# A change to a kernel

A Trainium2 kernel in Tile for eight cores. Each change is traced through the code before it is run; then its result is given, and at the end why.

## The inputs

From the reference program:

~~~python
D_MODEL = 2048
BATCH = 1
SEQ = 512
DEPTH = 1
HEAD_DIM = 128
D_MIX = D_MODEL
GLA_HEADS = D_MIX // 2 // HEAD_DIM
GLA_DK = HEAD_DIM // 2
GLA_DV = HEAD_DIM
GLA_RANK = 16
GLA_TAU = 16.0
GLA_CHUNK = 64
FOX_HEADS = D_MIX // 4 // HEAD_DIM
FOX_BLOCK = 128
MEM_HEADS = 4
MEM_TOKENS = 256
N_OUT_HEADS = GLA_HEADS + FOX_HEADS + MEM_HEADS
D_FF = 4 * D_MODEL
EPS = 1e-6
kernel_name = "hymba_gla_fox_memory_layer"
_drawn_inputs = setup_float32
def setup_float32(seed: int = 0) -> dict:
    key = jax.random.key(0)
    ks = jax.random.split(key, 20)
    n = jax.random.normal
    d_in = sum(_in_widths())
    return {
        "x": n(ks[0], (BATCH, SEQ, D_MODEL), jnp.float32),
        "mem": n(ks[1], (BATCH, MEM_TOKENS, D_MODEL), jnp.float32),
        "attn_norm_g": 1.0 + 0.02 * n(ks[2], (D_MODEL,), jnp.float32),
        "w_in": n(ks[3], (D_MODEL, d_in), jnp.float32) * D_MODEL ** -0.5,
        "gla_a_w2": n(ks[4], (GLA_RANK, GLA_HEADS * GLA_DK), jnp.float32) * GLA_RANK ** -0.5,
        "gla_a_b": 0.5 * n(ks[5], (GLA_HEADS * GLA_DK,), jnp.float32),
        "fox_f_b": 3.0 + 0.5 * n(ks[6], (FOX_HEADS,), jnp.float32),
        "fox_q_norm_g": 1.0 + 0.02 * n(ks[7], (HEAD_DIM,), jnp.float32),
        "fox_k_norm_g": 1.0 + 0.02 * n(ks[8], (HEAD_DIM,), jnp.float32),
        "mem_norm_g": 1.0 + 0.02 * n(ks[9], (D_MODEL,), jnp.float32),
        "w_mem_kv": n(ks[10], (D_MODEL, 2 * MEM_HEADS * HEAD_DIM), jnp.float32) * D_MODEL ** -0.5,
        "mem_q_norm_g": 1.0 + 0.02 * n(ks[11], (HEAD_DIM,), jnp.float32),
        "mem_k_norm_g": 1.0 + 0.02 * n(ks[12], (HEAD_DIM,), jnp.float32),
        "out_norm_g": 1.0 + 0.02 * n(ks[13], (N_OUT_HEADS * HEAD_DIM,), jnp.float32),
        "w_out": n(ks[14], (N_OUT_HEADS * HEAD_DIM, D_MODEL), jnp.float32) * (N_OUT_HEADS * HEAD_DIM) ** -0.5,
        "mlp_norm_g": 1.0 + 0.02 * n(ks[15], (D_MODEL,), jnp.float32),
        "w_up": n(ks[16], (D_MODEL, D_FF), jnp.float32) * D_MODEL ** -0.5,
        "w_down": n(ks[17], (D_FF, D_MODEL), jnp.float32) * D_FF ** -0.5,
    }
def setup_float32(seed=0):
    import zlib
    import numpy as np
    out = dict(_drawn_inputs(seed))
    spreads = {}
    factors = {'attn_norm_g': 2.889,
     'fox_q_norm_g': 8.0,
     'fox_k_norm_g': 8.0,
     'mem_norm_g': 7.567,
     'mem_q_norm_g': 8.0,
     'mem_k_norm_g': 8.0,
     'out_norm_g': 5.206,
     'mlp_norm_g': 9.009}
    for name, (base, spread) in spreads.items():
        noise = np.random.default_rng([zlib.crc32(name.encode()), seed]).standard_normal(out[name].shape)
        drawn = base * np.exp(spread * noise) if base else spread * noise
        out[name] = __import__('jax').numpy.asarray(drawn.astype(out[name].dtype))
    for name, factor in factors.items():
        out[name] = (out[name] * factor).astype(out[name].dtype)
    return out
def setup_inputs():
    return {k: jnp.asarray(v).astype(jnp.bfloat16) for k, v in setup_float32(0).items()}
~~~

## The kernel

This version passes the check below.

~~~python
import numpy as np
import concourse.bass as bass
from concourse import mybir
BF = mybir.dt.bfloat16
F32 = mybir.dt.float32
U8 = mybir.dt.uint8
AF = mybir.ActivationFunctionType
ALU = mybir.AluOpType
AX = mybir.AxisListType
GROUP = [list(range(8))]
EPS = 1e-6
NEG = -1.0e30
def input_shard_spec():
    eight = ("core_a", "core_b", "hbm")
    return {"w_up": (None, eight), "w_down": (None, eight)}
def _tables():
    flags = np.zeros((8, 2), np.float32)
    thr = np.zeros((8, 512), np.float32)
    for c in range(8):
        fox = c < 4
        flags[c] = [float(fox), float(not fox)]
        thr[c] = np.arange(512) if fox else 255.0
    return flags, thr
def kernel(tc, ins, outs):
    import ml_dtypes
    nc = tc.nc
    bf16 = ml_dtypes.bfloat16
    out = outs[0]
    x = ins["x"][0]
    mem = ins["mem"][0]
    w_in = ins["w_in"].rearrange("(k p) c -> p k c", p=128)
    w_mkv = ins["w_mem_kv"].rearrange("(k p) c -> p k c", p=128)
    w_out = ins["w_out"].rearrange("(k p) c -> p k c", p=128)
    w_up = ins["w_up"].rearrange("(k p) c -> p k c", p=128)
    w_dn = ins["w_down"].rearrange("(r f p) c -> p f r c", p=128, r=8)
    flags_np, thr_np = _tables()
    per_core = np.zeros((8, 128, 6), np.float32)
    per_core[:, :, 0:2] = flags_np[:, None, :]
    per_core[:, :, 2:6] = thr_np.reshape(8, 4, 128).transpose(0, 2, 1)
    per_core_d = nc.inline_tensor(per_core, name="hy_core")
    ident_d = nc.inline_tensor(np.eye(128, dtype=np.float32).astype(bf16), name="hy_ident")
    tri_np = (np.arange(128)[:, None] <= np.arange(128)[None, :]).astype(np.float32)
    band_np = tri_np.astype(bf16)
    band_d = nc.inline_tensor(band_np, name="hy_band")
    jj, ii = np.meshgrid(np.arange(128), np.arange(128), indexing="ij")
    keep_np = ((jj // 32 == ii // 32) & (jj <= ii)).astype(np.uint8)
    keep_d = nc.inline_tensor(keep_np, name="hy_keep")
    pid = nc.sync.partition_id()
    pid_pool = nc.gpsimd.partition_id()
    is_mem = pid // 4
    import contextlib
    with contextlib.ExitStack() as st:
        cst = st.enter_context(tc.sbuf_pool(name="cst", bufs=1))
        big = st.enter_context(tc.sbuf_pool(name="big", bufs=1))
        wk = st.enter_context(tc.sbuf_pool(name="wk", bufs=1))
        ps = st.enter_context(tc.psum_pool(name="ps", bufs=6))
        pst = st.enter_context(tc.psum_pool(name="pst", bufs=2))
        def psum(shape, dt=F32, name="mm"):
            return ps.tile(shape, dt, name=name, tag="mm")
        def psum_t(shape, dt=BF, name="tr"):
            return pst.tile(shape, dt, name=name, tag="tr")
        nc.scalar.preload_act_table_set("natural_log_exp_and_others")
        st.enter_context(tc.manual_schedule(engines={mybir.EngineType.PE, mybir.EngineType.SP}))
        wz = wk.tile([128, 512], BF, name="wz", tag="sq")
        nc.vector.memset(wz[:], 0.0)
        pw = psum([128, 512], name="pw")
        def warm(n, pw):
            for _ in range(n):
                nc.tensor.matmul(pw[:], lhsT=wz[:, 0:128], rhs=wz[:], start=True, stop=True)
        warm(4, pw)
        pid_pe = nc.tensor.partition_id()
        koff = (pid_pe // 4) * 512
        warm(4, pw)
        def col(dst, start, n):
            nc.sync.dma_start(out=dst, in_=w_in[:, :, bass.ds(start, n)])
        def unit(name, shape, dt=BF, tag=None):
            return big.tile(shape, dt, name=name, tag=tag or name)
        grow = cst.tile([32, 128], BF, name="grow")
        ident = cst.tile([128, 128], BF, name="ident")
        w2 = cst.tile([16, 128], BF, name="w2")
        ab = cst.tile([128, 1], BF, name="ab")
        for hh in range(2):
            nc.gpsimd.dma_start(out=w2[:, hh * 64:hh * 64 + 64], in_=ins["gla_a_w2"][:, bass.ds(pid_pool * 64, 64)])
            nc.gpsimd.dma_start(out=ab[hh * 64:hh * 64 + 64, :], in_=ins["gla_a_b"][bass.ds(pid_pool * 64, 64)].unsqueeze(1))
        pcore = cst.tile([128, 6], F32, name="pcore")
        nc.gpsimd.dma_start(out=pcore[:], in_=per_core_d[bass.ds(pid_pool, 1), :, :].rearrange("o p c -> (o p) c"))
        fb4 = cst.tile([128, 1], BF, name="fb4")
        nc.gpsimd.dma_start(out=fb4[:], in_=ins["fox_f_b"][bass.ds(pid_pool % 4, 1)].unsqueeze(1).to_broadcast([128, 1]))
        band = cst.tile([128, 128], BF, name="band")
        keep = cst.tile([128, 128], U8, name="keep")
        xr01, xr23, mr01 = [unit(n, [128, 2, 2048]) for n in ("xr01", "xr23", "mr01")]
        xr = [xr01[:, 0], xr01[:, 1], xr23[:, 0], xr23[:, 1]]
        mr = [mr01[:, 0], mr01[:, 1]]
        wp = [unit(f"wp{i}", [128, 2, 16, 128]) for i in range(3)]
        wqk, wq_, wk_, wv_, wgg, wgf = [wp[i // 2][:, i % 2] for i in range(6)]
        wv3 = unit("wv3", [128, 16, 146])
        nc.sync.dma_start(out=xr[0], in_=x[0:128, :])
        nc.sync.dma_start(out=ident[:], in_=ident_d[:, :])
        nc.sync.dma_start(out=grow[0:16, :], in_=ins["attn_norm_g"].rearrange("(k p) -> k p", p=128))
        nc.sync.dma_start(out=grow[16:32, :], in_=ins["mem_norm_g"].rearrange("(k p) -> k p", p=128))
        for b in range(1, 3):
            nc.sync.dma_start(out=xr[b], in_=x[b * 128:(b + 1) * 128, :])
        for kk in range(2):
            nc.sync.dma_start(out=xr[3][:, kk * 1024:(kk + 1) * 1024], in_=x[384:512, kk * 1024:(kk + 1) * 1024])
        for k in (0, 4, 8, 12):
            for i in range(2):
                nc.sync.dma_start(out=wqk[:, k:k + 4, i * 64:i * 64 + 64], in_=w_in[:, k:k + 4, bass.ds(pid * 64 + i * 512, 64)])
        for k in (0, 8):
            nc.sync.dma_start(out=wq_[:, k:k + 8, :], in_=w_in[:, k:k + 8, bass.ds(3088 + pid * 128 + is_mem * 1540, 128)])
        col(wv3[:, :, 128:144], 3072, 16)
        col(wv3[:, :, 144:145], 5136 + (pid % 4), 1)
        for k in (0, 8):
            nc.sync.dma_start(out=wv3[:, k:k + 8, 0:128], in_=w_in[:, k:k + 8, bass.ds(1024 + pid * 128, 128)])
        flags, thr = pcore[:, 0:2], pcore[:, 2:6]
        for b in range(2):
            nc.sync.dma_start(out=mr[b], in_=mem[b * 128:(b + 1) * 128, :])
        hg4 = cst.tile([128, 4], BF, name="hg4")
        for i, n in enumerate(["fox_q_norm_g", "mem_q_norm_g", "fox_k_norm_g", "mem_k_norm_g"]):
            nc.sync.dma_start(out=hg4[:, i:i + 1], in_=ins[n][:].unsqueeze(1))
        with tc.If(pid < 4) as cmp:
            for k in (0, 8):
                nc.sync.dma_start(out=wk_[:, k:k + 8, :], in_=w_in[:, k:k + 8, bass.ds(3600 + pid * 128, 128)])
            col(wv_, 4112 + pid * 128, 128)
        with cmp.Else():
            for k in (0, 8):
                nc.sync.dma_start(out=wk_[:, k:k + 8, :], in_=w_mkv[:, k:k + 8, bass.ds((pid % 4) * 128, 128)])
            nc.sync.dma_start(out=wv_, in_=w_mkv[:, :, bass.ds(512 + (pid % 4) * 128, 128)])
        nc.sync.dma_start(out=band[:], in_=band_d[:, :])
        nc.sync.dma_start(out=keep[:], in_=keep_d[:, :])
        gout = cst.tile([128, 256], BF, name="gout")
        og_g = ins["out_norm_g"]
        nc.sync.dma_start(out=gout[:, 0:128], in_=og_g[bass.ds(pid * 128, 128)].unsqueeze(0).to_broadcast([128, 128]))
        nc.sync.dma_start(out=gout[:, 128:256], in_=og_g[bass.ds(1024 + pid * 128, 128)].unsqueeze(0).to_broadcast([128, 128]))
        col(wgg, 2048 + pid * 128, 128)
        col(wgf, 4624 + pid * 128 + is_mem * 516, 128)
        wo = unit("wo", [128, 16, 256])
        for kb in range(0, 16, 8):
            nc.sync.dma_start(out=wo[:, kb:kb + 8, :], in_=w_out[:, kb:kb + 8, bass.ds(pid * 256, 256)])
        xow = cst.tile([128, 4, 256], BF, name="xow")
        nc.sync.dma_start(out=xow[:], in_=x.rearrange("(b p) d -> p b d", p=128)[:, :, bass.ds(pid * 256, 256)])
        gmc = cst.tile([128, 2], BF, name="gmc")
        for i in range(2):
            nc.sync.dma_start(out=gmc[:, i:i + 1], in_=ins["mlp_norm_g"][bass.ds(pid * 256 + i * 128, 128)].unsqueeze(1))
        wu = unit("wu", [128, 16, 1024])
        for k in [2 * r + i for i in range(2) for r in range(8)][:13]:
            nc.sync.dma_start(out=wu[:, k, :], in_=w_up[:, k, :])
        identf = cst.tile([128, 128], F32, name="identf")
        eps = cst.tile([128, 1], F32, name="eps")
        nc.vector.memset(eps[:], EPS)
        onesb = cst.tile([128, 128], BF, name="onesb")
        nc.vector.memset(onesb[:], 1.0)
        xT = big.tile([128, 16, 1024], BF, name="xT")
        A = cst.tile([128, 4, 128], BF, name="A")
        iot = cst.tile([128, 512], F32, name="iot")
        nc.gpsimd.iota(iot[:], pattern=[[1, 512]], base=0, channel_multiplier=0,
                       allow_small_or_imprecise_dtypes=True)
        rst = cst.tile([128, 8, 64], F32, name="rst")
        nc.gpsimd.memset(rst[:], 1.0)
        nc.gpsimd.memset(rst[:, :, 0:1], 0.0)
        u45 = unit("u45", [128, 2048], F32, "wd3")
        Crow = u45[:, 1536:2048]
        bias = [u45[:, 0:256], u45[:, 256:512], u45[:, 512:896], u45[:, 896:1408]]
        NB = [256, 256, 384, 512]
        for b in range(4):
            nc.gpsimd.tensor_scalar(out=bias[b], in0=iot[:, 0:NB[b]], scalar1=thr[:, b:b + 1], scalar2=NEG, op0=ALU.is_gt, op1=ALU.mult)
        gT = cst.tile([128, 32], F32, name="gT")
        pg = psum_t([128, 32], BF, "pg")
        nc.tensor.transpose(pg[:], grow[:], ident[0:32, 0:32])
        nc.vector.tensor_copy(gT[:], pg[:])
        nc.vector.tensor_copy(identf[:], ident[:])
        ss = cst.tile([128, 8], F32, name="ss")
        junk = wk.tile([128, 2048], BF, name="junk", tag="PT")
        def transposed(src, kk, bank):
            pt = bank([128, 8, 128], BF)
            for k8 in range(8):
                k = kk * 8 + k8
                nc.tensor.transpose(pt[:, k8, :], src[:, k * 128:(k + 1) * 128], ident[:])
            return pt
        def gained(pt, c0, g0, kk, eng, lo=0, hi=8):
            if eng == "v":
                nc.vector.tensor_tensor(
                    out=xT[:, kk * 8 + lo:kk * 8 + hi, c0:c0 + 128], in0=pt[:, lo:hi],
                    in1=gT[:, g0 + kk * 8 + lo:g0 + kk * 8 + hi].unsqueeze(2).to_broadcast([128, hi - lo, 128]), op=ALU.mult)
            else:
                for k8 in range(lo, hi):
                    k = kk * 8 + k8
                    nc.scalar.activation(out=xT[:, k, c0:c0 + 128], in_=pt[:, k8, :], func=AF.Copy,
                                         scale=gT[:, g0 + k:g0 + k + 1])
        def transpose_half(src, c0, g0, kk, eng, bank=psum_t):
            gained(transposed(src, kk, bank), c0, g0, kk, eng)
        def rsqrt_mean(dst, src, d):
            nc.scalar.activation(out=dst, in_=src, func=AF.Ln, scale=1.0 / d, bias=eps[0:src.shape[0], :])
            nc.scalar.activation(out=dst, in_=dst, func=AF.Exp, scale=-0.5)
        def proj(p, w, moving, k0=0, k1=16):
            for k in range(k0, k1):
                nc.tensor.matmul(p[:], lhsT=w[:, k, :], rhs=moving(k), start=(k == 0), stop=(k == 15))
        xmov = lambda k: xT[:, k, 0:512]
        smov = lambda k: xT[:, k, bass.ds(koff, 512)]
        def m_block(b, kk, eng):
            transpose_half(mr[b], 512 + b * 128, 16, kk, eng, psum)
        def square(src, col, eng):
            if eng == "s":
                nc.scalar.activation(out=junk[:], in_=src, func=AF.Square, accum_out=ss[:, col:col + 1])
            else:
                nc.vector.scalar_tensor_tensor(out=junkv[:], in0=src, scalar=1.0, in1=src, op0=ALU.mult, op1=ALU.mult,
                                               accum_out=ss[:, col:col + 1])
        gab = cst.tile([128, 4, 16], BF, name="gab")
        ffc_t = cst.tile([128, 4], F32, name="ffc")
        ffc = ffc_t[:]
        vg = cst.tile([128, 4, 128], BF, name="vg")
        rx = cst.tile([128, 4], F32, name="rx")
        def gv_mm(p, b, k0, k1):
            for k in range(k0, k1):
                nc.tensor.matmul(p[:], lhsT=xT[:, k, b * 128:(b + 1) * 128], rhs=wv3[:, k, 0:145],
                                 start=(k == 0), stop=(k == 15))
        def gv_block(b, p=None):
            if p is None:
                p = psum([128, 145])
                gv_mm(p, b, 0, 8)
            gv_mm(p, b, 8, 16)
            nc.vector.tensor_scalar(out=gab[:, b, :], in0=p[:, 128:144], scalar1=rx[:, b:b + 1], scalar2=None, op0=ALU.mult)
            nc.vector.tensor_scalar(out=ffc_t[:, b:b + 1], in0=p[:, 144:145], scalar1=rx[:, b:b + 1], scalar2=None, op0=ALU.mult)
            nc.scalar.activation(out=vg[:, b, :], in_=p[:, 0:128], func=AF.Copy, scale=rx[:, b:b + 1])
        gq = cst.tile([128, 2], F32, name="gq")
        g2 = cst.tile([128, 2], F32, name="g2")
        for i in range(2):
            nc.gpsimd.tensor_scalar(out=gq[:, i:i + 1], in0=hg4[:, 2 * i:2 * i + 1], scalar1=flags[:, 0:1], scalar2=None, op0=ALU.mult)
            nc.gpsimd.tensor_scalar(out=g2[:, i:i + 1], in0=hg4[:, 2 * i + 1:2 * i + 2], scalar1=flags[:, 1:2], scalar2=None, op0=ALU.mult)
        nc.gpsimd.tensor_tensor(out=gq[:], in0=gq[:], in1=g2[:], op=ALU.add)
        nc.gpsimd.tensor_scalar(out=gq[:, 0:1], in0=gq[:, 0:1], scalar1=128.0 ** -0.5, scalar2=None, op0=ALU.mult)
        abf = cst.tile([128, 1], F32, name="abf")
        nc.gpsimd.tensor_copy(abf[:], ab[:])
        fbf = cst.tile([128, 1], F32, name="fbf")
        nc.gpsimd.tensor_copy(fbf[:], fb4[:])
        qsc = cst.tile([128, 1], F32, name="qsc")
        nc.gpsimd.memset(qsc[0:64, :], 0.125)
        nc.gpsimd.memset(qsc[64:128, :], 1.0)
        sgn = cst.tile([128, 1], F32, name="sgn")
        nc.gpsimd.memset(sgn[0:64, :], 1.0 / 16.0)
        nc.gpsimd.memset(sgn[64:128, :], -1.0 / 16.0)
        Bl = cst.tile([128, 8], F32, name="Bl")
        nc.gpsimd.memset(Bl[0:64, :], 0.0)
        nc.gpsimd.memset(ss[:, 6:8], 0.0)
        kt = cst.tile([64, 2, 8, 2, 32], BF, name="kt")
        nc.gpsimd.memset(kt[:, 1, :, 1, :], 0.0)
        kh = cst.tile([128, 4, 2, 64], BF, name="kh")
        nc.gpsimd.memset(kh[:], 0.0)
        ae = cst.tile([128, 2, 4], F32, name="ae")
        aeb = cst.tile([128, 2, 4, 128], BF, name="aeb")
        u23 = unit("u23", [128, 4, 512], F32, "xr23")
        u01 = unit("u01", [128, 4, 512], F32, "xr01")
        def norm_floor(i, src):
            nc.gpsimd.tensor_scalar(out=ae[:, i, :], in0=src, scalar1=EPS / 16.0, scalar2=128.0 * EPS * EPS, op0=ALU.mult, op1=ALU.add)
            nc.gpsimd.tensor_copy(aeb[:, i], ae[:, i, :].unsqueeze(2).to_broadcast([128, 4, 128]))
        def raw_square(p, tag):
            sq = wk.tile([128, 512], BF, name="sq", tag=tag)
            nc.scalar.activation(out=sq[:], in_=p[:], func=AF.Square)
            return sq
        def raw_norm_sum(sq, i):
            p2 = psum([128, 512])
            nc.tensor.matmul(p2[:], lhsT=onesb[:], rhs=sq[:], start=True, stop=False)
            for b in range(4):
                nc.tensor.matmul(p2[:, b * 128:(b + 1) * 128], lhsT=aeb[:, i, b, :], rhs=ident[:], start=False, stop=(b == 3))
            return p2
        def scaled(p, g, rr, name):
            qn = cst.tile([128, 512], BF, name=name)
            nc.vector.scalar_tensor_tensor(out=qn[:], in0=p[:], scalar=g, in1=rr[:], op0=ALU.mult, op1=ALU.mult)
            return qn
        with tc.manual_schedule(engines={mybir.EngineType.DVE, mybir.EngineType.Activation}):
            transpose_half(xr[0], 0, 0, 0, "v", psum)
            pair = [psum([128, 4, 256], BF, "pair") for _ in range(2)]
            for b in range(2):
                for k8 in range(8):
                    nc.tensor.transpose(pair[k8 // 4][:, k8 % 4, b * 128:b * 128 + 128], xr[b][:, 1024 + k8 * 128:1152 + k8 * 128], ident[:])
                if b == 0:
                    transpose_half(xr[1], 128, 0, 0, "v", psum)
            for k8 in range(8):
                nc.scalar.activation(out=xT[:, 8 + k8, 0:256], in_=pair[k8 // 4][:, k8 % 4, :], func=AF.Copy,
                                     scale=gT[:, 8 + k8:9 + k8])
            transpose_half(xr[2], 256, 0, 0, "v", psum)
            late2 = transposed(xr[2], 1, psum)
            last0 = transposed(xr[3], 0, psum)
            gained(last0, 384, 0, 0, "v", 0, 4)
            gained(late2, 256, 0, 1, "v", 0, 4)
            gained(last0, 384, 0, 0, "s", 4, 8)
            gained(late2, 256, 0, 1, "s", 4, 8)
            transpose_half(xr[3], 384, 0, 1, "v", psum)
            nc.gpsimd.memset(xT[:, :, 768:1024], 0.0)
            nc.gpsimd.memset(A[:], 0.0)
            junkv = unit("junkv", [128, 2048], BF, "oA0")
            for b in range(4):
                square(xr[b], b, "ssvv"[b])
            rsqrt_mean(rx[:], ss[:, 0:4], 2048)
            norm_floor(0, ss[:, 0:4])
            pqk = psum([128, 512])
            warm(1, pqk)
            proj(pqk, wqk, xmov)
            pq = psum_t([128, 512], F32, "pq")
            proj(pq, wq_, xmov, 0, 8)
            proj(pq, wq_, xmov, 8, 16)
            sqq = raw_square(pq, "sq")
            rb = wk.tile([128, 4, 128], F32, name="rb")
            nc.vector.tensor_copy(rb[:], rx[:].unsqueeze(2).to_broadcast([128, 4, 128]))
            pr = psum([128, 512])
            for b in range(4):
                nc.tensor.transpose(pr[:, b * 128:(b + 1) * 128], rb[:, b, :], identf[:])
            Rx = cst.tile([128, 512], F32, name="Rx")
            nc.scalar.copy(Rx[:], pr[:])
            QK = u23[:, 0]
            nc.vector.scalar_tensor_tensor(out=QK, in0=pqk[:], scalar=qsc[:], in1=Rx[:], op0=ALU.mult, op1=ALU.mult)
            pg2 = [psum([128, 145]) for _ in range(2)]
            for b in range(2):
                gv_mm(pg2[b], b, 0, 8)
            gv_block(0, pg2[0])
            square(mr[0], 4, "s")
            gv_block(1, pg2[1])
            square(mr[1], 5, "s")
            m_block(0, 0, "v")
            m_block(0, 1, "v")
            gv_block(2)
            m_block(1, 0, "v")
            m_block(1, 1, "s")
            gv_block(3)
            pk = psum([128, 512])
            proj(pk, wk_, smov, 0, 2)
            pga = psum_t([16, 512], BF, "pga")
            for b in range(4):
                nc.tensor.transpose(pga[:, b * 128:(b + 1) * 128], gab[:, b, :], ident[:])
            gaT = cst.tile([16, 512], BF, name="gaT")
            nc.vector.tensor_copy(gaT[:], pga[:])
            t4 = wk.tile([128, 4], F32, name="lst4")
            lf = cst.tile([128, 4], F32, name="lf")
            nc.scalar.activation(out=t4[:], in_=ffc, func=AF.Abs, bias=fbf[:])
            nc.scalar.activation(out=t4[:], in_=t4[:], func=AF.Exp, scale=-1.0)
            nc.scalar.activation(out=t4[:], in_=t4[:], func=AF.Ln, bias=1.0)
            nc.vector.tensor_scalar(out=lf[:], in0=ffc, scalar1=fbf[:], scalar2=0.0, op0=ALU.add, op1=ALU.min)
            p2q = raw_norm_sum(sqq, 0)
            rrq = wk.tile([128, 512], F32, name="rr", tag="rr")
            nc.scalar.activation(out=rrq[:], in_=p2q[:], func=AF.Ln, scale=1.0 / 128)
            nc.scalar.activation(out=rrq[:], in_=rrq[:], func=AF.Exp, scale=-0.5)
            lfh = cst.tile([128, 4], BF, name="lfh")
            lfl = cst.tile([128, 4], BF, name="lfl")
            nc.vector.tensor_tensor(out=lf[:], in0=lf[:], in1=t4[:], op=ALU.subtract)
            nc.vector.tensor_scalar(out=lf[:], in0=lf[:], scalar1=flags[:, 0:1], scalar2=None, op0=ALU.mult)
            nc.vector.tensor_copy(lfh[:], lf[:])
            nc.vector.tensor_tensor(out=lfl[:], in0=lf[:], in1=lfh[:], op=ALU.subtract)
            lfb = wk.tile([128, 2, 4, 128], BF, name="lfb")
            nc.gpsimd.tensor_copy(lfb[:, 0], lfh[:].unsqueeze(2).to_broadcast([128, 4, 128]))
            nc.gpsimd.tensor_copy(lfb[:, 1], lfl[:].unsqueeze(2).to_broadcast([128, 4, 128]))
            proj(pk, wk_, smov, 2, 6)
            pz = psum([128, 512])
            nc.tensor.matmul(pz[:], lhsT=w2[:], rhs=gaT[:], start=True, stop=True)
            proj(pk, wk_, smov, 6, 12)
            la = u23[:, 1]
            t = wk.tile([128, 512], F32, name="lst")
            nc.scalar.activation(out=t[:], in_=pz[:], func=AF.Abs, bias=abf[:])
            nc.scalar.activation(out=t[:], in_=t[:], func=AF.Exp, scale=-1.0)
            nc.scalar.activation(out=t[:], in_=t[:], func=AF.Ln, bias=1.0)
            qn = scaled(pq, gq[:, 0:1], rrq, "qn")
            nc.vector.tensor_scalar(out=la, in0=pz[:], scalar1=abf[:], scalar2=0.0, op0=ALU.add, op1=ALU.min)
            nc.vector.tensor_tensor(out=la, in0=la, in1=t[:], op=ALU.subtract)
            pc = psum([128, 512])
            for b in range(4):
                for hl in range(2):
                    nc.tensor.matmul(pc[:, b * 128:b * 128 + 128], lhsT=lfb[:, hl, b, :], rhs=band[:],
                                     start=(b == 0 and hl == 0), stop=(b == 3 and hl == 1))
            proj(pk, wk_, smov, 12, 16)
            nc.scalar.copy(Crow[:, 0:128], pc[:, 0:128])
            skk = raw_square(pk, "vT")
            for b in range(1, 4):
                nc.scalar.activation(out=Crow[:, b * 128:b * 128 + 128], in_=pc[:, b * 128:b * 128 + 128], func=AF.Identity,
                                     bias=Crow[:, b * 128 - 1:b * 128])
            rkv = cst.tile([128, 4], F32, name="rkv")
            sk4 = cst.tile([128, 4], F32, name="sk4")
            nc.gpsimd.tensor_scalar(out=rkv[:], in0=ss[:, 4:8], scalar1=flags[:, 1:2], scalar2=None, op0=ALU.mult)
            nc.gpsimd.tensor_scalar(out=sk4[:], in0=ss[:, 0:4], scalar1=flags[:, 0:1], scalar2=None, op0=ALU.mult)
            nc.gpsimd.tensor_tensor(out=sk4[:], in0=sk4[:], in1=rkv[:], op=ALU.add)
            norm_floor(1, sk4[:])
            def gate_mm(w, b, p, k0=0, k1=16):
                for k in range(k0, k1):
                    nc.tensor.matmul(p, lhsT=xT[:, k, b * 128:(b + 1) * 128], rhs=w[:, k, :], start=(k == 0), stop=(k == 15))
            def sigmoid(dst, src):
                nc.scalar.activation(out=dst, in_=src, func=AF.Exp, scale=-1.0)
                nc.scalar.activation(out=dst, in_=dst, func=AF.Ln, bias=1.0)
                nc.scalar.activation(out=dst, in_=dst, func=AF.Exp, scale=-1.0)
            ssum = cst.tile([128, 4], F32, name="ssum")
            PT = wk.tile([128, 4, 512], BF, name="PT")
            P = [wk.tile([128, NB[b]], BF, name=f"P{b}") for b in range(4)]
            so = cst.tile([128, 2, 4], F32, name="so")
            fo = cst.tile([128, 2, 4], F32, name="fo")
            junk2 = wk.tile([128, 128], BF, name="junk2")
            og = [cst.tile([128, 4, 128], BF, name=f"og{j}") for j in range(2)]
            oT = [cst.tile([128, 512], BF, name=f"oT{j}") for j in range(2)]
            hs = wk.tile([128, 4, 128], F32, name="hs", tag="qs")
            sg = wk.tile([128, 4, 128], F32, name="sg", tag="rr")
            h1 = wk.tile([128, 4, 128], F32, name="h1", tag="lfb")
            AG = "R p c -> S p R c"
            def half(t, th):
                return t[:, :, th * 256:(th + 1) * 256]
            def gate_one(b):
                nc.vector.tensor_scalar(out=h1[:, b], in0=pgf[b][:], scalar1=rx[:, b:b + 1], scalar2=-44.0, op0=ALU.mult, op1=ALU.max)
            def gate_sig(b):
                sigmoid(h1[:, b], h1[:, b])
            def gain_one(b):
                nc.vector.tensor_tensor(out=h1[:, b], in0=h1[:, b], in1=gout[:, 128:256], op=ALU.mult)
            pl = {}
            def scores(b):
                pl[b] = psum([128, NB[b]], name="pl")
                nc.tensor.matmul(pl[b][:], lhsT=qn[:, b * 128:(b + 1) * 128], rhs=kn[:, 0:NB[b]], start=True, stop=True)
            def softmax(b):
                Lg = wk.tile([128, NB[b]], F32, name="L", tag=("rb", "lfb2", "rr2", "L")[b])
                nm = wk.tile([128, 1], F32, name="nm", tag=f"nm{b}")
                nc.vector.tensor_tensor_reduce(out=Lg[:], in0=pl[b][:], in1=bias[b], scale=-1.0, scalar=3.0e38,
                                               op0=ALU.add, op1=ALU.min, accum_out=nm[:])
                nc.scalar.activation(out=P[b][:], in_=Lg[:], func=AF.Exp, scale=-1.0, bias=nm[:], accum_out=ssum[:, b:b + 1])
            def probs_mm(b):
                pp = psum_t([128, 4, 128])
                for j in range(NB[b] // 128):
                    nc.tensor.transpose(pp[:, j, :], P[b][:, j * 128:(j + 1) * 128], ident[:])
                return pp
            def probs_evac(b, pp):
                nb = NB[b] // 128
                nc.vector.tensor_copy(PT[:, 0:nb, b * 128:(b + 1) * 128], pp[:, 0:nb, :])
            pgg = [psum([128, 2, 128], name="pgg")]
            gate_mm(wgg, 0, pgg[0][:, 0])
            p2k = raw_norm_sum(skk, 1)
            gate_mm(wgg, 1, pgg[0][:, 1])
            pgg.append(psum([128, 2, 128], name="pgg"))
            gate_mm(wgg, 2, pgg[1][:, 0])
            gate_mm(wgg, 3, pgg[1][:, 1])
            Bc = u23[:, 2].rearrange("p (c t) -> p c t", c=8)
            nc.vector.tensor_tensor_scan(out=u23[:, 2], data0=rst[:].rearrange("p c t -> p (c t)"),
                                         data1=la, initial=0.0, op0=ALU.mult, op1=ALU.add)
            nc.vector.tensor_copy(Bl[64:128, :], Bc[64:128, :, 63])
            B32 = u23[:, 2].rearrange("p (c s t) -> p (c s) t", c=8, s=2)
            D1 = u01[:, 0].rearrange("p (a t) -> p a t", a=16)
            D2 = u01[:, 1].rearrange("p (a t) -> p a t", a=8)
            D3 = u23[:, 3, 0:256].rearrange("p (a t) -> p a t", a=8)
            E1 = u01[:, 2].rearrange("p (a t) -> p a t", a=16)
            E2 = u01[:, 3].rearrange("p (a t) -> p a t", a=8)
            E3 = u23[:, 3, 256:512].rearrange("p (a t) -> p a t", a=8)
            QKc = u23[:, 0].rearrange("p (c s t) -> p c s t", c=8, s=2)
            qt = cst.tile([64, 512], BF, name="qt")
            P2 = cst.tile([128, 512], BF, name="P2")
            decb = cst.tile([64, 64, 7], F32, name="decb", tag="rst")
            dec = cst.tile([64, 8], F32, name="dec")
            def decayed_mask(b):
                nc.gpsimd.tensor_tensor(out=bias[b], in0=bias[b], in1=Crow[:, 0:NB[b]], op=ALU.subtract)
            with tc.manual_schedule(engines={mybir.EngineType.Pool}):
                nc.vector.tensor_tensor(out=D1, in0=B32, in1=B32[:, :, 15:16].to_broadcast([128, 16, 32]), op=ALU.subtract)
                nc.vector.tensor_scalar(out=D1, in0=D1, scalar1=-1280.0, scalar2=1280.0, op0=ALU.max, op1=ALU.min)
                nc.gpsimd.tensor_tensor(out=D2, in0=Bc, in1=Bl[:].unsqueeze(2).to_broadcast([128, 8, 64]), op=ALU.subtract)
                nc.vector.tensor_tensor(out=D3[64:128], in0=Bc[64:128, :, 0:32],
                                        in1=Bc[64:128, :, 47:48].to_broadcast([64, 8, 32]), op=ALU.subtract)
                for b in range(2):
                    nc.vector.tensor_scalar(out=hs[:, b], in0=pgg[0][:, b], scalar1=rx[:, b:b + 1], scalar2=None, op0=ALU.mult)
                decayed_mask(0)
                decayed_mask(1)
                nc.gpsimd.memset(decb[:, :, 0:1], 0.0)
                rrk = wk.tile([128, 512], F32, name="rr", tag="rr2")
                nc.scalar.activation(out=rrk[:], in_=p2k[:], func=AF.Ln, scale=1.0 / 128)
                nc.scalar.activation(out=E1, in_=D1, func=AF.Exp, scale=sgn[:])
                nc.scalar.activation(out=rrk[:], in_=rrk[:], func=AF.Exp, scale=-0.5)
                nc.scalar.activation(out=E2, in_=D2, func=AF.Exp, scale=sgn[:])
                nc.scalar.activation(out=E3[64:128], in_=D3[64:128], func=AF.Exp, scale=-1.0 / 16.0)
                nc.scalar.activation(out=dec[:], in_=Bc[0:64, :, 63], func=AF.Exp, scale=1.0 / 16.0)
                nc.vector.tensor_tensor(out=qt[:], in0=u23[0:64, 0], in1=u01[0:64, 2], op=ALU.mult)
                kn = scaled(pk, gq[:, 1:2], rrk, "kn")
                nc.vector.tensor_tensor(out=P2[:], in0=QK, in1=u01[:, 3], op=ALU.mult)
                nc.vector.tensor_tensor(out=kt[:, 0].rearrange("p c s t -> p (c s t)"), in0=u23[64:128, 0], in1=u01[64:128, 2], op=ALU.mult)
                decayed_mask(2)
                nc.gpsimd.tensor_copy(decb[:, :, 1:7], dec[:, 1:7].unsqueeze(1).to_broadcast([64, 64, 6]))
                nc.gpsimd.tensor_tensor(out=kt[:, 1, :, 0, :], in0=QKc[64:128, :, 0, :], in1=E3[64:128], op=ALU.mult)
                for b in range(2, 4):
                    nc.scalar.activation(out=hs[:, b], in_=pgg[b // 2][:, b % 2], func=AF.Copy, scale=rx[:, b:b + 1])
                nc.gpsimd.tensor_scalar(out=hs[:], in0=hs[:], scalar1=-44.0, scalar2=None, op0=ALU.max)
                decayed_mask(3)
                scores(0)
                scores(1)
                scores(2)
                scores(3)
                pkh = psum_t([128, 4, 64])
                for b in range(4):
                    nc.tensor.transpose(pkh[:, b, :], P2[64:128, b * 128:(b + 1) * 128], ident[64:128, 64:128])
                pv = psum([128, 512], name="pv")
                proj(pv, wv_, smov, 0, 2)
                for par in range(2):
                    nc.scalar.copy(kh[par * 64:par * 64 + 64, :, par, :], pkh[par * 64:par * 64 + 64])
                for b in range(3):
                    softmax(b)
                sigmoid(sg[:], hs[:])
                pkv = [psum([64, 64, 7], name="pkv") for _ in range(2)]
                for c in range(7):
                    for vh in range(2):
                        nc.tensor.matmul(pkv[vh][:, :, c], lhsT=kh[:, c // 2, c % 2, :],
                                         rhs=vg[:, c // 2, vh * 64:vh * 64 + 64], start=True, stop=True)
                pA = [psum([128, 4, 128], name="pA") for _ in range(2)]
                for s in range(2):
                    for b in range(4):
                        nc.tensor.matmul(pA[s][:, b, :], lhsT=kt[:, s, 2 * b:2 * b + 2].rearrange("p c s t -> p (c s t)"),
                                         rhs=qt[:, b * 128:(b + 1) * 128], start=True, stop=True)
                St = cst.tile([64, 2, 64, 7], BF, name="St")
                for vh in range(2):
                    nc.vector.tensor_tensor_scan(out=St[:, vh].rearrange("p v c -> p (v c)"), data0=decb[:].rearrange("p v c -> p (v c)"),
                                                 data1=pkv[vh][:].rearrange("p v c -> p (v c)"), initial=0.0, op0=ALU.mult, op1=ALU.add)
                nc.gpsimd.tensor_tensor(out=hs[:], in0=hs[:], in1=gout[:, 0:128].unsqueeze(1).to_broadcast([128, 4, 128]), op=ALU.mult)
                nc.gpsimd.tensor_tensor(out=sg[:], in0=sg[:], in1=hs[:], op=ALU.mult)
            nc.vector.copy_predicated(A[:], keep[:].unsqueeze(1).to_broadcast([128, 4, 128]), pA[0][:])
            for c0 in (0, 64):
                nc.vector.tensor_copy(A[c0:c0 + 32, :, c0 + 32:c0 + 64], pA[1][c0:c0 + 32, :, c0 + 32:c0 + 64])
            softmax(3)
            proj(pv, wv_, smov, 2, 8)
            for b in range(2):
                probs_evac(b, probs_mm(b))
            proj(pv, wv_, smov, 8, 12)
            va = cst.tile([128, 4, 128], BF, name="va")
            def values():
                pvt = psum_t([128, 4, 128])
                for b in range(4):
                    nc.tensor.transpose(pvt[:, b, :], vT[:, b * 128:(b + 1) * 128], ident[:])
                nc.vector.tensor_tensor(out=va[:], in0=pvt[:], in1=rkv[:].unsqueeze(2).to_broadcast([128, 4, 128]), op=ALU.mult)
            def attend(th):
                pa = psum([128, 2, 128], name="pa")
                for b in (2 * th, 2 * th + 1):
                    nb = NB[b] // 128
                    for j in range(nb):
                        nc.tensor.matmul(pa[:, b % 2, :], lhsT=PT[:, j, b * 128:(b + 1) * 128], rhs=va[:, j, :],
                                         start=(j == 0), stop=(j == nb - 1))
                return pa
            def head_squares(pa, th):
                for b in (2 * th, 2 * th + 1):
                    nc.scalar.activation(out=junk2[:], in_=pa[:, b % 2, :], func=AF.Square, accum_out=so[:, 1, b:b + 1])
            def head_floor(th):
                sl = slice(2 * th, 2 * th + 2)
                f = fo[:, 1, sl]
                nc.vector.scalar_tensor_tensor(out=f, in0=ssum[:, sl], scalar=128.0 * EPS, in1=ssum[:, sl], op0=ALU.mult, op1=ALU.mult)
                nc.vector.tensor_tensor(out=f, in0=f, in1=so[:, 1, sl], op=ALU.add)
            def head_root(th):
                f = fo[:, 1, 2 * th:2 * th + 2]
                nc.scalar.activation(out=f, in_=f, func=AF.Ln, scale=1.0 / 128)
                nc.scalar.activation(out=f, in_=f, func=AF.Exp, scale=-0.5)
            def gated(pa, th):
                for b in (2 * th, 2 * th + 1):
                    nc.vector.scalar_tensor_tensor(out=og[1][:, b], in0=pa[:, b % 2, :], scalar=fo[:, 1, b:b + 1], in1=h1[:, b],
                                                   op0=ALU.mult, op1=ALU.mult)
            po = psum([128, 4, 128], name="po")
            for b in range(4):
                for r0, n in ((0, 64), (64, 64)) if b == 0 else ((0, 128),):
                    nc.tensor.matmul(po[r0:r0 + n, b, :], lhsT=A[:, b, r0:r0 + n], rhs=vg[:, b, :], start=True, stop=(n == 64 and r0 == 0))
                for par in range(2):
                    c = 2 * b + par
                    for vh in range(2):
                        if c:
                            nc.tensor.matmul(po[par * 64:par * 64 + 64, b, vh * 64:vh * 64 + 64],
                                             lhsT=P2[0:64, c * 64:c * 64 + 64], rhs=St[:, vh, :, c - 1],
                                             start=False, stop=(vh == 1))
            for b in range(4):
                nc.scalar.activation(out=junk2[:], in_=po[:, b, :], func=AF.Square, accum_out=so[:, 0, b:b + 1])
            rsqrt_mean(fo[:, 0, :], so[:, 0, :], 128)
            for b in range(2, 4):
                probs_evac(b, probs_mm(b))
            proj(pv, wv_, smov, 12, 16)
            vT = wk.tile([128, 512], BF, name="vT", tag="sq")
            nc.scalar.copy(vT[:], pv[:])
            rsqrt_mean(rkv[:], sk4[:], 2048)
            for b in range(4):
                nc.vector.scalar_tensor_tensor(out=og[0][:, b], in0=po[:, b, :], scalar=fo[:, 0, b:b + 1], in1=sg[:, b],
                                               op0=ALU.mult, op1=ALU.mult)
            pgf = [psum([128, 128], name="pgf") for _ in range(2)]
            gate_mm(wgf, 0, pgf[0][:], 0, 13)
            values()
            gate_mm(wgf, 0, pgf[0][:], 13, 16)
            ph = {}
            def warm_w_out(th):
                for i in range(2):
                    ph[i, th] = psum([128, 256], name="ph")
                    for b in range(2):
                        nc.tensor.matmul(ph[i, th][:, b * 128:(b + 1) * 128], lhsT=xow[:, 2 * th + b, i * 128:(i + 1) * 128],
                                         rhs=ident[:], start=(b == 0), stop=False)
            def w_out_part(i, th, j):
                for r in range(8):
                    nc.tensor.matmul(ph[i, th][:], lhsT=wo[:, j * 8 + r, i * 128:(i + 1) * 128],
                                     rhs=oA[j][:, r, th * 256:(th + 1) * 256], start=False, stop=(j == 1 and r == 7))
            oA = [unit(f"oA{j}", [128, 8, 512]) for j in range(2)]
            with tc.collective(replica_groups=GROUP, shared_outs=[oA[0][:], oA[1][:]], sems=4) as cc:
                sm = cc.sems
                def send_attended(th):
                    pt = psum_t([128, 256])
                    for b in (2 * th, 2 * th + 1):
                        nc.tensor.transpose(pt[:, (b % 2) * 128:(b % 2) * 128 + 128], og[1][:, b, :], ident[:])
                    nc.vector.tensor_copy(oT[1][:, th * 256:(th + 1) * 256], pt[:])
                    inc = cc.remote_dma_broadcast_einops(half(oA[1], th), oT[1][:, th * 256:(th + 1) * 256], remote_sem=sm[1 + 2 * th], repeat=AG)
                    cc.wait_inc(sm[1 + 2 * th], inc, acquire=[half(oA[1], th)])
                pt = psum_t([128, 512])
                for b in range(4):
                    nc.tensor.transpose(pt[:, b * 128:(b + 1) * 128], og[0][:, b, :], ident[:])
                for th in range(2):
                    ts = slice(th * 256, th * 256 + 256)
                    nc.scalar.copy(oT[0][:, ts], pt[:, ts])
                    inc = cc.remote_dma_broadcast_einops(half(oA[0], th), oT[0][:, ts], remote_sem=sm[2 * th], repeat=AG)
                    cc.wait_inc(sm[2 * th], inc, acquire=[half(oA[0], th)])
                gate_mm(wgf, 1, pgf[1][:])
                gate_one(0)
                gate_sig(0)
                pa = [attend(th) for th in range(2)]
                head_squares(pa[0], 0)
                gate_one(1)
                gate_sig(1)
                nc.vector.tensor_copy(wu[:, 11:16:2, 0], oT[0][:, 256:259])
                for k in (11, 13, 15):
                    nc.sync.dma_start(out=wu[:, k, :], in_=w_up[:, k, :])
                pgf += [psum([128, 128], name="pgf") for _ in range(2)]
                gate_mm(wgf, 2, pgf[2][:])
                gate_mm(wgf, 3, pgf[3][:])
                gain_one(0)
                head_floor(0)
                head_root(0)
                head_squares(pa[1], 1)
                gain_one(1)
                gate_one(2)
                gate_sig(2)
                gated(pa[0], 0)
                head_floor(1)
                head_root(1)
                gate_one(3)
                gate_sig(3)
                warm_w_out(0)
                send_attended(0)
                gain_one(2)
                gain_one(3)
                gated(pa[1], 1)
                w_out_part(0, 0, 0)
                w_out_part(1, 0, 0)
                warm_w_out(1)
                send_attended(1)
                w_out_part(0, 1, 0)
                w_out_part(1, 1, 0)
        hT = cst.tile([128, 2, 512], BF, name="hT", tag="Rx")
        hsq = wk.tile([128, 2, 512], BF, name="hsq", tag="rb")
        late = unit("late", [128, 16384], BF, "xT")
        hA = [late[:, i * 4096:(i + 1) * 4096].rearrange("p (r t) -> p r t", r=8) for i in range(2)]
        gmf = cst.tile([128, 2], F32, name="gmf")
        nc.gpsimd.tensor_copy(gmf[:], gmc[:])
        ssl = cst.tile([128, 4], F32, name="ssl")
        ssA = cst.tile([128, 8, 4], F32, name="ssA")
        h = cst.tile([128, 2, 512], BF, name="h", tag="aeb")
        hq = unit("hq", [128, 4, 2, 128], F32, "wo")
        wd = [unit(f"wd{g}", [128, 2, 8, 256], BF, f"wp{g}" if g < 3 else "wd3") for g in range(4)]
        def load_wd(g, after):
            nc.vector.tensor_copy(wd[g][:, :, 0, 0], after)
            for f in range(2):
                nc.sync.dma_start(out=wd[g][:, f], in_=w_dn[:, 2 * g + f])
        with tc.collective(replica_groups=GROUP, shared_outs=[hA[0], hA[1]], sems=4) as cc:
            sm = cc.sems
            for th in range(2):
                ts = slice(th * 256, (th + 1) * 256)
                for i in range(2):
                    w_out_part(i, th, 1)
                    nc.vector.tensor_scalar(out=hT[:, i, ts], in0=ph[i, th][:], scalar1=gmf[:, i:i + 1], scalar2=None, op0=ALU.mult)
                    inc = cc.remote_dma_broadcast_einops(half(hA[i], th), hT[:, i, ts], remote_sem=sm[2 * th + i], repeat=AG)
                    cc.wait_inc(sm[2 * th + i], inc, acquire=[half(hA[i], th)])
                    nc.scalar.activation(out=hsq[:, i, ts], in_=ph[i, th][:], func=AF.Square)
                for i in range(2):
                    nc.scalar.copy(h[:, i, ts], ph[i, th][:])
        load_wd(0, hT[:, 1, 510:512])
        uA = [late[:, 8192:12288], late[:, 12288:16384]]
        uA += [unit(f"uA{k}", [128, 4096], BF, t)[:] for k, t in enumerate(("oA0", "oA1", "xr01", "xr23", "mr01", "wv3"))]
        uA = [t.rearrange("p (r f t) -> p r f t", r=8, f=2) for t in uA]
        us = [cst.tile([128, 2, 256], BF, name=f"us{k}", tag=t)
              for k, t in enumerate(("vg", "A", "gaT", "qt", "P2", "kn", "qn", "va"))]
        with tc.collective(replica_groups=GROUP, shared_outs=uA + [ssA[:]], sems=9) as cc:
            sm = cc.sems
            def row_sums():
                pss = psum_t([128, 4], F32)
                for b in range(4):
                    for i in range(2):
                        nc.tensor.matmul(pss[:, b:b + 1], lhsT=hsq[:, i, b * 128:(b + 1) * 128], rhs=onesb[:, 0:1],
                                         start=(i == 0), stop=(i == 1))
                nc.vector.tensor_copy(ssl[:], pss[:])
                inc = cc.remote_dma_broadcast_einops(ssA[:], ssl[:], remote_sem=sm[8], repeat=AG)
                cc.wait_inc(sm[8], inc, acquire=[ssA[:]])
            def own_columns(i):
                pt = psum_t([128, 4, 128], name="phq")
                for b in range(4):
                    nc.tensor.transpose(pt[:, b, :], h[:, i, b * 128:(b + 1) * 128], ident[:])
                nc.scalar.copy(hq[:, :, i, :], pt[:])
            def up_part(p, th, f, i):
                for r in range(8):
                    nc.tensor.matmul(p[:], lhsT=wu[:, 2 * r + i, f * 128:(f + 1) * 128],
                                     rhs=hA[i][:, r, th * 256:(th + 1) * 256],
                                     start=(i == 0 and r == 0), stop=(i == 1 and r == 7))
            for th in range(2):
                pu = {}
                for f in range(8):
                    slot = th * 4 + f // 2
                    for ff in (range(4) if th == 0 and f == 0 else [f]):
                        if ff not in pu:
                            pu[ff] = psum([128, 256], name="pu")
                            up_part(pu[ff], th, ff, 0)
                    up_part(pu[f], th, f, 1)
                    rl = wk.tile([128, 256], F32, name=f"rl{f % 2}", tag=("sq", "vT")[f % 2])
                    nc.scalar.activation(out=rl[:], in_=pu[f][:], func=AF.Relu)
                    nc.vector.tensor_tensor(out=us[slot][:, f % 2], in0=rl[:], in1=rl[:], op=ALU.mult)
                    if f % 2:
                        inc = cc.remote_dma_broadcast_einops(uA[slot].rearrange("p r f t -> p r (f t)"),
                                                             us[slot][:].rearrange("p f t -> p (f t)"),
                                                             remote_sem=sm[slot], repeat=AG)
                        cc.wait_inc(sm[slot], inc, acquire=[uA[slot]])
                    if th == 0 and f == 2:
                        row_sums()
                    if th == 0 and f in (4, 6):
                        own_columns(f // 2 - 2)
                    if th == 0 and f in (1, 3, 5):
                        load_wd((f + 1) // 2, us[slot][:, 1, 254:256])
        r2 = cst.tile([128, 4], F32, name="r2")
        nc.vector.reduce_sum(out=r2[:], in_=ssA[:].rearrange("p r b -> p b r"), axis=AX.X)
        nc.vector.tensor_scalar(out=r2[:], in0=r2[:], scalar1=1.0 / 2048, scalar2=EPS, op0=ALU.mult, op1=ALU.add)
        nc.vector.reciprocal(r2[:], r2[:])
        Fb = unit("F", [128, 4, 2048], BF, "wu")
        fin = [cst.tile([128, 256], BF, name=f"fin{b}", tag=t) for b, t in enumerate(("kh", "kt", "St", "finx"))]
        with tc.collective(replica_groups=GROUP, shared_outs=[Fb[:]], sems=7) as cc:
            sm = cc.sems
            for b in range(4):
                p = psum([128, 256], name="py")
                for g in range(4):
                    for r in range(8):
                        for f in range(2):
                            nc.tensor.matmul(p[:], lhsT=uA[(b // 2) * 4 + g][:, r, f, (b % 2) * 128:(b % 2) * 128 + 128],
                                             rhs=wd[g][:, f, r, :], start=(g == 0 and r == 0 and f == 0),
                                             stop=(g == 3 and r == 7 and f == 1))
                nc.vector.scalar_tensor_tensor(out=fin[b][:], in0=p[:], scalar=r2[:, b:b + 1],
                                               in1=hq[:, b].rearrange("p i c -> p (i c)"), op0=ALU.mult, op1=ALU.add)
                for p0, n, s in [(0, 128, b)] if b < 3 else [(32 * q, 32, 3 + q) for q in range(4)]:
                    part = Fb[p0:p0 + n, b, :]
                    inc = cc.remote_dma_broadcast_einops(part, fin[b][p0:p0 + n, :], remote_sem=sm[s], repeat="R p c -> S p (R c)")
                    cc.wait_inc(sm[s], inc, acquire=[part])
                    nc.sync.dma_start(out=out[0, b * 128 + p0:b * 128 + p0 + n, :], in_=part)
~~~

## The check

Each version is built for the chip and then run in the instruction-level simulator with its race detector on. The run must end, and the outputs must be finite and agree with the reference within bounds. A version can fail by a data race, a semaphore race, a deadlock, NaN or inf, wrong values, a read of memory that it has not written, or a refusal by the build. The simulator fills memory that was never written with NaN and refuses most reads of bytes that still belong to an earlier tile. Tile gives a tile its slot at its first write; tiles of one tag take their slots in the order in which the code first writes them, while other ready work may be reordered; a deadlock over slots is found when the kernel is built.

## Change 1, to the kernel above

~~~diff
--- before.py
+++ after.py
@@ -196,8 +196,24 @@
                 nc.tensor.matmul(p[:], lhsT=w[:, k, :], rhs=moving(k), start=(k == 0), stop=(k == 15))
         xmov = lambda k: xT[:, k, 0:512]
         smov = lambda k: xT[:, k, bass.ds(koff, 512)]
-        def m_block(b, kk, eng):
-            transpose_half(mr[b], 512 + b * 128, 16, kk, eng, psum)
+        def transposed_into(pt, src, kk):
+            for k8 in range(8):
+                k = kk * 8 + k8
+                nc.tensor.transpose(pt[:, k8, :], src[:, k * 128:(k + 1) * 128], ident[:])
+        def key_step(mem_part, fox_part, b):
+            pt = mt if b is not None else []
+            with tc.If(pid_pe < 4) as cmp:
+                for k in range(*fox_part):
+                    nc.tensor.matmul(pk[:], lhsT=wk_[:, k, :], rhs=xT[:, k, 0:512], start=False, stop=(k == 15))
+            with cmp.Else():
+                if b is not None:
+                    for kk in range(2):
+                        transposed_into(pt[kk], mr[b], kk)
+                else:
+                    for k in range(*mem_part):
+                        nc.tensor.matmul(pk[:, 0:256], lhsT=wk_[:, k, :], rhs=xT[:, k, 512:768], start=False, stop=(k == 15))
+            for kk in range(len(pt)):
+                gained(pt[kk], 512 + b * 128, 16, kk, "vv" [kk] if b == 0 else "vs"[kk])
         def square(src, col, eng):
             if eng == "s":
                 nc.scalar.activation(out=junk[:], in_=src, func=AF.Square, accum_out=ss[:, col:col + 1])
@@ -301,6 +317,9 @@
             sqq = raw_square(pq, "sq")
             rb = wk.tile([128, 4, 128], F32, name="rb")
             nc.vector.tensor_copy(rb[:], rx[:].unsqueeze(2).to_broadcast([128, 4, 128]))
+            mt = [psum([128, 8, 128], BF, "mt") for _ in range(2)]
+            for m in mt:
+                nc.vector.memset(m[:].rearrange("p a b -> p (a b)").bitcast(F32), 0.0)
             pr = psum([128, 512])
             for b in range(4):
                 nc.tensor.transpose(pr[:, b * 128:(b + 1) * 128], rb[:, b, :], identf[:])
@@ -315,14 +334,11 @@
             square(mr[0], 4, "s")
             gv_block(1, pg2[1])
             square(mr[1], 5, "s")
-            m_block(0, 0, "v")
-            m_block(0, 1, "v")
             gv_block(2)
-            m_block(1, 0, "v")
-            m_block(1, 1, "s")
             gv_block(3)
             pk = psum([128, 512])
-            proj(pk, wk_, smov, 0, 2)
+            nc.tensor.matmul(pk[:], lhsT=A[:, 0], rhs=A[:].rearrange("p b c -> p (b c)"), start=True, stop=False)
+            key_step(0, (0, 5), 0)
             pga = psum_t([16, 512], BF, "pga")
             for b in range(4):
                 nc.tensor.transpose(pga[:, b * 128:(b + 1) * 128], gab[:, b, :], ident[:])
@@ -347,10 +363,10 @@
             lfb = wk.tile([128, 2, 4, 128], BF, name="lfb")
             nc.gpsimd.tensor_copy(lfb[:, 0], lfh[:].unsqueeze(2).to_broadcast([128, 4, 128]))
             nc.gpsimd.tensor_copy(lfb[:, 1], lfl[:].unsqueeze(2).to_broadcast([128, 4, 128]))
-            proj(pk, wk_, smov, 2, 6)
+            key_step(1, (5, 9), 1)
             pz = psum([128, 512])
             nc.tensor.matmul(pz[:], lhsT=w2[:], rhs=gaT[:], start=True, stop=True)
-            proj(pk, wk_, smov, 6, 12)
+            key_step((0, 7), (9, 13), None)
             la = u23[:, 1]
             t = wk.tile([128, 512], F32, name="lst")
             nc.scalar.activation(out=t[:], in_=pz[:], func=AF.Abs, bias=abf[:])
@@ -364,7 +380,7 @@
                 for hl in range(2):
                     nc.tensor.matmul(pc[:, b * 128:b * 128 + 128], lhsT=lfb[:, hl, b, :], rhs=band[:],
                                      start=(b == 0 and hl == 0), stop=(b == 3 and hl == 1))
-            proj(pk, wk_, smov, 12, 16)
+            key_step((7, 16), (13, 16), None)
             nc.scalar.copy(Crow[:, 0:128], pc[:, 0:128])
             skk = raw_square(pk, "vT")
             for b in range(1, 4):
~~~

### Trace

1. The hunks, in order.
   - Hunk 1 removes `m_block`. It adds `transposed_into`, and `key_step`, which holds a `tc.If(pid_pe < 4)`/`Else` of PE work followed by `gained` outside the branch.
   - Hunk 2 adds two PSUM tiles `mt`, tag "mm", [128,8,128] BF, each zeroed by a VectorE memset through an F32 view.
   - Hunk 3 removes four `m_block` calls and `proj(pk, wk_, smov, 0, 2)`. It adds a start matmul of `A` by `A` into `pk`, then `key_step(0, (0, 5), 0)`.
   - Hunk 4 turns `proj` 2–6 and 6–12 into `key_step(1, (5, 9), 1)` and `key_step((0, 7), (9, 13), None)`.
   - Hunk 5 turns `proj` 12–16 into `key_step((7, 16), (13, 16), None)`.

2. Names and arguments. In the first two calls `mem_part` is the integer 0 or 1; is it ever unpacked? `range(*mem_part)` stands under `else` of `if b is not None`, and those calls pass b = 0 and 1, so it is not reached. `mt` and `pk` are closure names of `kernel`, assigned before the first call. With b None, `pt = []` and the final loop makes no trip. No call of `m_block` remains.

3. Contraction coverage of `pk`. Cores 0–3 run k = 0..4, 5..8, 9..12, 13..15: all 16, each once, over `xT[:, k, 0:512]`, which is what `smov` gave with koff 0. Cores 4–7 run 0..6 and 7..15: all 16, over `xT[:, k, 512:768]` into `pk[:, 0:256]`. The earlier moving operand was 512:1024, whose last 256 columns are zero by `memset(xT[:, :, 768:1024], 0.0)`, so `pk[:, 256:512]` must be zero.

4. Does the opening matmul give that zero, and set the bits? `nc.gpsimd.memset(A[:], 0.0)` precedes it in the code, and `A` is next written by `copy_predicated`, far later. `lhsT=A[:, 0]` is [128,128] and the moving view is [128,512]: exactly one bank of fp32 output. With `start=True` it clears the bank's bits and writes 0 in all 512 columns on all 128 partitions. The Trainium skill's PSUM page says a later matmul without `first_mm` adds where the bit is set, so every key matmul adds onto zero. The read of `A` after the Pool memset is a tile dependency, which Tile turns into a wait.

5. On cores 4–7 the columns 256:512 never see a `stop=True`. Does that matter? The same page says that `last_mm` has no observable effect on hardware, and the k = 15 matmul into the same bank, on the same 128 partitions, does carry `stop=True`. The read by `raw_square(pk, "vT")` comes after all four units in the code and depends on them. The values are zero, and `norm_floor(1, ...)` adds a positive floor before Ln, as it did for the same zeros formerly.

6. Now `mt` on the cores that skip the transposes. On cores 0–3 the `Else` does not run, so `gained(pt[kk], ...)` reads only what the memset wrote. The view is 8·128 BF = 1024 elements = 512 F32 words, the whole 2 KiB bank, so every byte was written. The F32 form also satisfies the 4-byte write rule for VectorE into PSUM. `xT[:, :, 512:768]` becomes 0 times gT, finite, and these cores never read it, since koff is 0.

7. On cores 4–7, trip b=0: for kk 0 and 1, eight transposes write `mt[kk][:, 0..7]` from `mr[0]`. Each output is a run of 128 BF starting on a multiple of 256 bytes, so pairs fall on aligned words, and transposes overwrite rather than add to the memset. `gained` then writes `xT[:, 0:8 | 8:16, 512:640]` on VectorE. Trip b=1 reuses the same two tiles: is the overwrite ordered behind the first reads? Both refer to the same tile objects, so Tile records PE-write after DVE-read and waits at the branch unit. Then kk=0 goes to VectorE and kk=1 to ScalarE, into columns 640:768, with gain offset 16 as before. The third call's reads of 512:768 follow in code order.

8. Bank conflict: the memsets and gains touch the two `mt` banks, while PE works in other tiles such as `pr`, `pg2` or `pk`, or in `mt` itself. Live tiles do not share a bank, and same-tile pairs are serialized across engines, so none is unordered.

9. Slots of "mm", six. By the memsets the earlier xT transposes are evacuated by instructions ahead on DVE and ACT, and `pw` has had its last use, so beside `pqk` five are free. Then `pqk, mt0, mt1, pr, pg2[0], pg2[1]` makes six. The next tile, in `gv_block(2)`, needs one back: `pr` ends at `nc.scalar.copy(Rx...)` and `pqk` at the QK product, neither waiting on later PE work. `gv_block(3)` can take the other of those two, and `pk` follows releases by gv evacuations. With `pk`, `mt0`, `mt1` held, `p2q` has room, and so have `pz` and `pc` of the six. No slot cycle appears.

10. Queue cycles, with DVE, ACT and PE in program order. The first unit needs `wk_`, `mr`, `ident`, xT, the memsets and the opening matmul, all earlier. DVE gains b=0 need only that unit; `gaT` then needs `pga`, queued after it on PE. `rrq` on ACT needs `p2q`, issued before the second unit. The second unit needs the b=0 gains only. ACT's b=1 gain stands behind `rrq` and before `t`, which needs `pz`; `pz` on PE follows the second unit but waits on no b=1 gain except through slots. No cycle.

11. The branch itself. `pid_pe` is a value of the PE, and both arms hold PE instructions only, so only that engine decides. In the first two calls the waits on `wk_` or `mr` occur within one arm only; Tile treats an If as one unit, and the later gains sit outside. The printed `tc.If(pid < 4)` on SP has the same form with DMAs. How the builder balances semaphores over arms is not printed. The `wk_` loads precede everything, and removing the `proj` parts removes no other wait.

12. Later readers: `proj(pv, wv_, smov, ...)` on cores 4–7 reads 512:1024, all written by then. `kn` still reads `pk` after the fourth unit.

13. Nothing traced breaks. The riskiest access is the unconditional `gained(pt[kk], ...)` on cores that skip the transposes, closed by `nc.vector.memset(m[:]...bitcast(F32), 0.0)`. The remaining doubt is matmuls of one accumulation group spread over conditional blocks. The forecast is a pass.

Verdict before the run: it passes the check (chance of passing: 80 in 100).

### Result

The version passed the check.

## Why change 1 passed

A near version read memory that it had not written, or went out of bounds:

~~~text
concourse.bass_interp.WorkerFailure: Worker process crashed during simulation: 1 (exit code 1), 2 (exit code 1), 3 (exit code 1), 4 (exit code 1)
Worker 1 raised RuntimeError: Attempt to read data for psum tensor mt_510 (id: 19) accessed memory that's potentially conflicting with
- mm_379 (line 59, id: 11)
(The other workers' errors are in this exception's `raised`, and on stderr.)
~~~

From that version to this one:

~~~diff
--- before.py
+++ after.py
@@ -202,7 +202,5 @@
                 nc.tensor.transpose(pt[:, k8, :], src[:, k * 128:(k + 1) * 128], ident[:])
         def key_step(mem_part, fox_part, b):
-            pt = [psum([128, 8, 128], BF, "mt") for _ in range(2)] if b is not None else []
-            for p in pt:
-                nc.tensor.transpose(p[:, 0, 0:32], onesb[0:32, :], ident[0:32, 0:32])
+            pt = mt if b is not None else []
             with tc.If(pid_pe < 4) as cmp:
                 for k in range(*fox_part):
@@ -320,4 +318,7 @@
             rb = wk.tile([128, 4, 128], F32, name="rb")
             nc.vector.tensor_copy(rb[:], rx[:].unsqueeze(2).to_broadcast([128, 4, 128]))
+            mt = [psum([128, 8, 128], BF, "mt") for _ in range(2)]
+            for m in mt:
+                nc.vector.memset(m[:].rearrange("p a b -> p (a b)").bitcast(F32), 0.0)
             pr = psum([128, 512])
             for b in range(4):
~~~

The place most easily broken is `gained(pt[kk], ...)`, which runs outside the branch on every core and reads all of `mt`, while the transposes that fill `mt` run only in the `Else` arm, on cores 4–7. What keeps it right is `nc.vector.memset(m[:].rearrange("p a b -> p (a b)").bitcast(F32), 0.0)`: 1024 two-byte elements seen as 512 words, the whole 2 KiB bank, written unconditionally before any read.

The near version instead wrote `p[:, 0, 0:32]` by one small transpose, 32 of 1024 columns. Its message names a read of `mt_510` that conflicts with `mm_379`, an earlier PSUM tile: the bytes the transpose left out still belonged to that tile. The message does not name the instruction, but only `gained` reads `mt`, and in the `Else` arm eight transposes fill each tile, so the failing read is `gained` on a core that took the `If` arm. The four workers named, 1 to 4, fit the four such cores if workers are counted from 1. The deciding rule comes from the description of the simulator under "The check" and from the message: most reads of bytes of an earlier tile, `gained`'s among them, are refused until the new tile has written them.

The key sum also holds: `start=True` on the product of zeroed `A` covers all 512 columns of `pk`, so both arms' `start=False` matmuls add onto zero, and columns 256:512 on cores 4–7 stay zero, as the PSUM page's accumulate rule gives.

The trace in hindsight. Step 6 decided it: it counted 512 words per partition and tied the unconditional read to the memset. Step 4 closed the accumulation risk.

Step 9 counts the slots rightly: "Then `pqk, mt0, mt1, pr, pg2[0], pg2[1]` makes six", and `p2` of `raw_norm_sum` then finds slots freed by evacuations.

Step 11 rested on unprinted builder behaviour ("How the builder balances semaphores over arms is not printed"); the pass settles that, and step 13's doubt about a group spread over conditional blocks, for the build and the simulator. On the chip: not run.

To carry over. When the writes of a tile move into one arm of a branch and its reader stays outside, check that an unconditional write covers every byte the reader takes, counted in bytes, on the cores that skip the arm.
